# A change to a kernel

A Trainium2 kernel in Tile. Each change is traced through the code before it is run; then its result is given, and at the end why.

## The inputs

From the reference program:

~~~python
D_MODEL = 1024
BATCH = 1
SEQ = 256
DEPTH = 2
BLOCK = 128
NORM_EPS = 1e-6
SWA_WINDOW = 128
SWA_HEADS = 4
SWA_KV_HEADS = 2
SWA_HEAD_DIM = 64
CONV_WIDTH = 256
CONV_K = 3
MLA_HEADS = 4
MLA_Q_RANK = 256
MLA_KV_RANK = 128
MLA_NOPE_DIM = 64
MLA_ROPE_DIM = 32
MLA_V_DIM = 64
ROPE_THETA = 10000.0
SB_HEADS = 4
SB_HEAD_DIM = 64
GROUP_WIDTH = 256
N_GROUPS = 4
D_MIX = GROUP_WIDTH * N_GROUPS
A_Q = SWA_HEADS * SWA_HEAD_DIM
A_KV = SWA_KV_HEADS * SWA_HEAD_DIM
SB_W = SB_HEADS * SB_HEAD_DIM
IN_SIZES = (A_Q, A_KV, A_KV,
            CONV_WIDTH, CONV_WIDTH, CONV_WIDTH,
            MLA_Q_RANK, MLA_KV_RANK, MLA_ROPE_DIM,
            SB_W, SB_W, SB_W,
            D_MIX)
D_IN = int(sum(IN_SIZES))
SPLIT_IDX = [int(v) for v in np.cumsum(IN_SIZES)[:-1]]
N_META = 16
DN_HEADS = 4
DN_DK = 128
DN_DV = 128
DN_KEY = DN_HEADS * DN_DK
DN_VAL = DN_HEADS * DN_DV
CONV_W = 4
CHUNK = 64
SA_HEADS = 8
SA_DH = 64
SA_W = SA_HEADS * SA_DH
IDX_HEADS = 8
IDX_DH = 64
K_MAX = 256
def setup_inputs(seed=0):
    out = dict(first_inputs(seed))
    for name, value in second_inputs(seed + 1).items():
        if name != "x":
            out[name + "_2"] = value
    return out
def setup_inputs(seed=0):
    import zlib
    import numpy as np
    out = dict(_drawn_inputs(seed))
    spreads = {}
    factors = {'attn_sinks': 2.828,
     'conv_b': 4.582,
     'mla_q_norm': 2.947,
     'dn_norm_g_2': 8.0,
     'b_grp_2': 8.0,
     'b_rtr_2': 7.144}
    for name, (base, spread) in spreads.items():
        noise = np.random.default_rng([zlib.crc32(name.encode()), seed]).standard_normal(out[name].shape)
        drawn = base * np.exp(spread * noise) if base else spread * noise
        out[name] = __import__('jax').numpy.asarray(drawn.astype(out[name].dtype))
    for name, factor in factors.items():
        out[name] = (out[name] * factor).astype(out[name].dtype)
    return out
~~~

## The kernel

This version passes the check below. Parts that the changes do not touch are left out, as marked.

~~~python
import numpy as np
import concourse.bass as bass
import concourse.tile as tile
from concourse import mybir
F = mybir.dt.float32
FR = mybir.dt.float32r
BF = mybir.dt.bfloat16
I32 = mybir.dt.int32
AF = mybir.ActivationFunctionType
OP = mybir.AluOpType
AX = mybir.AxisListType
PSUM = bass.MemoryType.PSUM
NEG = -1.0e30
D = 1024
TM1 = 256
CAP = 64
MAIN = 64
EPS = 1e-6
WARM0 = 20
ASIDE = ({0: (0,), 1: (), 2: ()}, {1: (), 2: ()})
EARLY = (0, 0), (0, 1)
RING2 = 12, 13
FIRSTW = 3
PIECE = 512
WARM3 = 16, 16
WARM2 = 24, 10, 10
WARM1 = 8
GORD = (1, 3, 2, 0)
SEQ = (1, "conv", 3, 2, 0)
PAIRS = [*range(0, 16), *range(32, 48), *range(16, 32), *range(48, 64)]
SWAP = [(i + 16) % 32 for i in range(32)]
def _consts():
# ... lines 33 to 43 left out
    same = (j // 64) == (i // 64)
# ... lines 45 to 61 left out
    c["i32"] = np.broadcast_to(np.arange(32), (128, 32))
    c["slot"] = np.where(np.arange(128)[:, None] % 64 >= MAIN, -7, 0) + (2 * np.arange(16)[None, :] + np.arange(128)[:, None] // 64) * 512 + np.arange(128)[:, None] % 64
    freq = 10000.0 ** (-np.arange(16, dtype=np.float32) / np.float32(16))
    c["freq"] = np.broadcast_to(freq.astype(np.float32), (128, 16))
    return {k: np.ascontiguousarray(np.asarray(v, np.float32)) for k, v in c.items()}
_C = _consts()
MASKS = ["lt", "causal_neg", "window_neg", "dn_a", "dn_l", "lev1", "lev2", "lev4", "lev8", "lev16", "lev32", "lev1t", "ident"]
FIRST = ["freq", "eps6", "one", "ident"]
# ... lines 70 to 73 left out
NFIRST = sum(_COFF[_k][1] for _k in FIRST)
CONST = np.concatenate([_C[_k] for _k in _COFF], 1)
CMASK = np.concatenate([_C[_k] for _k in MASKS], 1)
# ... lines 77 to 89 left out
TT = ((0, 16), (16, 144), (144, 272))
ALPHA = float((2.0 * 2) ** 0.25)
def _cols(w, idx):
    return w[:, idx].reshape(8, 128, len(idx)).transpose(1, 0, 2).reshape(128, -1)
# ... lines 94 to 148 left out
    order = ["iq", "dk", "dq", "dv", "dz", "sk", "sq", "sv"]
# ... lines 150 to 168 left out
    w13 = np.concatenate([f("w1"), f("w3")], 3)
# ... lines 170 to 172 left out
class K:
    def __init__(self, tc, ins, outs):
        self.tc, self.nc, self.ins, self.outs = tc, tc.nc, ins, outs
        self.flip = 0
        self.ring = 4
    def c(self, name):
        o, n = _COFF[name]
        return self.cst[:, o:o + n]
    def b(self, name):
        o = MASKS.index(name) * 128
        return self.mask[:, o:o + 128]
    def ps(self, tag="ps"):
        return self.pp.tile([128, 512], F, name=tag, tag=tag, bufs=4)
    def sb(self, pool):
        def make(shape, name, dt=F, tag=None, bufs=1):
            n = int(np.prod(shape[1:])) * (2 if dt == BF else 4) * bufs
            self.rec[tag or name] = max(n, self.rec.get(tag or name, 0))
            return pool.tile(shape, dt, name=name, tag=tag or name, bufs=bufs)
        self.rec = {}
        return make
    def evac(self, out, in_, eng=None):
        nc = self.nc
        if eng is None:
            self.flip ^= 1
            eng = "a" if self.flip else "v"
        if eng == "a":
            nc.scalar.copy(out, in_)
        else:
            nc.vector.tensor_copy(out, in_)
    def setup(self, ctx):
        nc, tc = self.nc, self.tc
        self.cp = ctx.enter_context(tc.tile_pool(name="const", bufs=1))
        self.wp = ctx.enter_context(tc.tile_pool(name="wring", bufs=1))
        self.rp = ctx.enter_context(tc.tile_pool(name="resid", bufs=1))
        x = [self.rp.tile([128, 1024], F, name=f"x{t}", tag=f"h{t + 1}") for t in range(2)]
        self.pp = ctx.enter_context(tc.tile_pool(name="psum", bufs=4, space=PSUM))
        self.cst = self.cp.tile([128, CONST.shape[1]], F, name="cst")
        self.pos_i = self.cp.tile([128, 2], I32, name="pos_i")
        self.vec1 = [self.cp.tile([128, V1N], F, name=f"vec1_{l}") for l in range(2)]
        self.vec2 = [self.cp.tile([128, V2N], F, name=f"vec2_{l}") for l in range(2)]
# ... lines 213 to 218 left out
        self.h0 = self.rp.tile([128, 1024], F, name="h0", tag="h0")
        self.junk = self.cp.tile([128, 512], BF, name="junk")
        self.ident = self.c("ident")
        self.mask = self.cp.tile([128, CMASK.shape[1]], BF, name="mask")
        self.identb, self.causb, self.windb = self.b("ident"), self.b("causal_neg"), self.b("window_neg")
        self.onesb = self.cp.tile([128, 128], BF, name="onesb")
        nc.vector.memset(self.onesb, 1.0)
        self.zerob = self.cp.tile([128, 128], BF, name="zerob")
        nc.vector.memset(self.zerob, 0.0)
        self.mhalf = self.cp.tile([128, 8], F, name="mhalf")
        nc.vector.memset(self.mhalf, -0.5)
        return x
    def warm(self, n):
        p = self.ps().rearrange("p (i c) -> p i c", i=4)
        for i in range(n):
            m = self.nc.tensor.matmul(p, self.zerob, self.zerob[:, None, :].to_broadcast([128, 4, 128]), start=True, stop=True)
            self.tc.keep_in_program_order(m)
    def late(self, raw):
        nc = self.nc
        nc.sync.dma_start(self.cst[:, NFIRST:], self.ins["cst"][:, NFIRST:])
        nc.sync.dma_start(self.vec1[1], self.ins["vec1"][1])
        nc.sync.dma_start(self.h0[:16], self.ins["meta"])
        for l in range(2):
            nc.sync.dma_start(self.vec2[l], self.ins["vec2"][l])
        nc.sync.dma_start(raw, self.ins["cmask"])
        nc.vector.tensor_copy(self.mask, raw)
    def wtile(self, src, cols, k=8):
        w = self.wp.tile([128, 2048], F, name="w", tag="w", bufs=self.ring)
        self.nc.sync.dma_start(w[:, :k * cols], src)
        return w[:, :k * cols].rearrange("p (k c) -> p k c", k=k)
    def wsplit(self, sb, src, cols, k=8, tags=None, aside=0):
        nc = self.nc
        n = k * cols
        w = self.wp.tile([128, 2048], F, name="w", tag="w", bufs=self.ring)
# ... lines 253 to 268 left out
    def act_set(self, name):
        return self.tc.keep_in_program_order(self.nc.scalar.preload_act_table_set(name)).ins
    def rsqrt(self, out, in_, scale, eps, mul=1.0):
        nc = self.nc
        nc.scalar.activation(out, in_, AF.Ln, bias=self.c(eps)[:in_.shape[0]], scale=scale)
        nc.scalar.activation(out, out, AF.Exp, scale=-0.5)
    def rope_tables1(self, tmp):
        nc = self.nc
        self.cs1 = self.cp.tile([128, 2, 2, 16], F, name="cs1")
# ... lines 278 to 300 left out
    def block1(self, x):
        with self.tc.tile_pool(name="act1", bufs=1, reuse_waits="tile") as ap:
# ... lines 303 to 320 left out
    def sums1(self, sb, x, t):
        ss = sb([128, 2], "ss", bufs=2)
        for hf in range(2):
            self.nc.scalar.activation(sb([128, 512], "junkx", BF, tag="bc"), x[t][:, hf * 512:(hf + 1) * 512], AF.Square,
                                      accum_out=ss[:, hf:hf + 1])
        return ss
    def rs1(self, sb, ss, n=128, eps=EPS):
        nc = self.nc
        b = sb([128, 1], "rsb", bufs=3)[:n]
        nc.vector.tensor_scalar(b, ss[:n, 0:1], 1.0 / D, eps, op0=OP.mult, op1=OP.add)
        rs = sb([128, 1], "rs", bufs=3)[:n]
        nc.scalar.activation(rs, ss[:n, 1:2], AF.Ln, bias=b, scale=1.0 / D)
        self.rooted = nc.scalar.activation(rs, rs, AF.Exp, scale=-0.5)
        return rs
    def scale1(self, sb, x, t, first=False):
# ... lines 336 to 363 left out
    def layer1(self, l, x, sb):
# ... lines 365 to 368 left out
        V = lambda k, i=0: vec[:, V1OFF[k] + i:V1OFF[k] + i + 1]
        hh, hl = self.hx
        units = ["av", 4, 0, 1, 2, 3, 5]
# ... lines 372 to 390 left out
        def fm(u, half, p=None):
            w = unit(u)
            p = self.ps("mm")[:, :256] if p is None else p
            c = slice(half * 128, half * 128 + 128)
            for j, (a, b) in enumerate(((w[0], hh), (w[0], hl), (w[1], hh))):
                for k in range(8):
                    nc.tensor.matmul(p, a[:, k, c], b[:, k], start=j == 0 and k == 0, stop=j == 2 and k == 7)
            return p
        def tm(u, t, n):
            w = unit(u)
            p = self.ps("mm")[:, :n]
            s = slice(t * 128, (t + 1) * 128)
            for j, (a, b) in enumerate(((hh, w[0]), (hl, w[0]), (hh, w[1]))):
                for k in range(8):
                    nc.tensor.matmul(p, a[:, k, s], b[:, k], start=j == 0 and k == 0, stop=j == 2 and k == 7)
            return p
# ... lines 407 to 450 left out
        def gate(g):
            p = self.ps("mm")
            for i in range(2):
                fm(9 + g, i, p[:, i * 256:(i + 1) * 256])
                if i:
                    self.silu(sg[:, 2 * g:2 * g + 2].rearrange("p i q -> p (i q)"), p, sb([128, 512], "ge"))
                yield
            here.add(("g", g))
# ... lines 459 to 475 left out
        yh, yl = sb([128, 8, 256], "yh", FR), sb([128, 8, 256], "yl", FR)
# ... lines 477 to 491 left out
        def wait(*names):
            while not all(n in here for n in names):
                yield
# ... lines 495 to 515 left out
        def softmax(t, ps, scale, sinks):
            P = (k4("P1") if t else k2("P0")).rearrange("p (h k) -> p h k", h=4)
# ... lines 518 to 566 left out
        def attend():
# ... lines 568 to 603 left out
            for i in range(2):
                H = slice(i, 4, 2)
# ... lines 606 to 642 left out
            for hp in range(2):
                H = slice(2 * hp, 2 * hp + 2)
# ... lines 645 to 672 left out
            def c_terms(h):
                r = slice(64 * (h % 2), 64 * (h % 2) + 64)
                return [(qn[r, h // 2], kn[r, h // 2]), (qr[r, h // 2], kr[r])]
# ... lines 676 to 695 left out
            def a_terms(h):
                r = slice(64 * (h // 2), 64 * (h // 2) + 64)
                return [(aq[r, h % 2], ak[r])]
# ... lines 699 to 706 left out
        def norms():
            for g in GORD:
                yield from wait(g, ("g", g))
                finish(g)
                yield
# ... lines 712 to 718 left out
        gm = self.wp.tile([128, 2048], F, name="gm", tag="w", bufs=self.ring) if l else None
        gpost = gm[:, :1024] if l else sb([128, 1024], "gpost")
        src = self.ins["npost"]
        nc.sync.dma_start(gpost, bass.AP(tensor=src.tensor, offset=src.offset + l * 1024, ap=[[0, 128], [1, 1024]]))
        mx = [k4("mxo0"), gm[:, 1024:] if l else k4("mxo1")]
        acc = {}
        def out(t, us, groups):
            for g in groups:
                for u in us:
# ... lines 728 to 733 left out
                    for j, (a, b) in enumerate(((yh, w[0]), (yl, w[0]), (yh, w[1]))):
                        for k in (2 * g, 2 * g + 1):
                            nc.tensor.matmul(o, a[:, k, s], b[:, k], start=u % 2 == 0 and (g, j, k) == (GORD[0], 0, 2 * g),
                                             stop=u % 2 == 1 and (g, j, k) == (GORD[-1], 2, 2 * g + 1))
        def sums(t, hf, ss):
            p = acc[t, hf]
            nc.scalar.activation(self.junk, p, AF.Square, accum_out=ss[:, hf:hf + 1])
            nc.vector.tensor_mul(mx[t][:, hf * 512:(hf + 1) * 512], p, gpost[:, hf * 512:(hf + 1) * 512])
        def add(t, ss):
            rs = self.rs1(small, ss)
            for hf in range(2):
                c = slice(hf * 512, (hf + 1) * 512)
                nc.vector.scalar_tensor_tensor(x[t][:, c], mx[t][:, c], rs, x[t][:, c], op0=OP.mult, op1=OP.add)
# ... lines 747 to 765 left out
        def post():
            sums(1, 0, ssq[1])
            add(1, ssq[1])
        return post
    def silu(self, out, p, e):
        nc = self.nc
        nc.scalar.activation(e, p, AF.Exp, scale=-1.0)
        nc.scalar.activation(e, e, AF.Ln, bias=self.c("one")[:e.shape[0]])
        nc.scalar.activation(e, e, AF.Exp, scale=-1.0)
        nc.vector.tensor_mul(out, e, p)
    def rpow(self, out, in_, scale, eps):
        nc = self.nc
        n = in_.shape[0]
        nc.gpsimd.tensor_scalar(out, in_, scale, eps, op0=OP.mult, op1=OP.add)
        nc.gpsimd.tensor_tensor(out, out, self.mhalf[:n, :in_.shape[1]], op=OP.pow)
    def rows(self, dst, l, name):
        src = self.ins["rows2"]
        off = src.offset + (l * 4 + ROWS2.index(name)) * 1024
        self.nc.scalar.dma_start(dst, bass.AP(tensor=src.tensor, offset=off, ap=[[0, 128], [512, 2], [1, 512]]))
        return [dst[:, 0], dst[:, 1]]
    def turned(self, h, tiles):
        res = {}
        for t in tiles:
            n = TT[t][1] - TT[t][0]
            for q in range(2):
                p = res[t, q] = self.ps()
                for c in range(4):
                    self.nc.tensor.transpose(p[:, c * 128:c * 128 + n], h[t][:n, (4 * q + c) * 128:(4 * q + c + 1) * 128],
                                             self.ident[:n, :n])
        return res
    def transposed(self, dst, h, tiles, lo=None, eng=None, got=None):
        nc = self.nc
        for (t, q), p in (got or self.turned(h, tiles)).items():
            a, b = TT[t]
            v = p.rearrange("p (c n) -> p c n", c=4)[:, :, :b - a]
            o = dst[:, 4 * q:4 * q + 4, a:b]
            if lo is None:
                self.evac(o, v, eng)
            else:
                nc.scalar.copy(o, v)
                nc.vector.tensor_sub(lo[:, 4 * q:4 * q + 4, a:b], v, o.bitcast(F))
    def spreads(self, u, s, n, between=None):
        nc = self.nc
        nm, q = s[:n, 2:3], s[:, 3:5]
        nc.vector.tensor_scalar(nm, s[:n, 0:1], s[:n, 1:2], -1.0 / D, op0=OP.add, op1=OP.mult)
        for hf in range(2):
            nc.scalar.activation(self.junk[:n], u[hf][:n], AF.Square, bias=nm, accum_out=q[:n, hf:hf + 1])
        if between:
            between(nm)
        return nm, self.rs1(self.small, q, n, 1e-5)
    def layernorm(self, items, g, b):
        nc = self.nc
        todo = []
        def scale(o, v, n, nm, aside):
            for hf in range(2):
                if hf not in aside:
                    nc.vector.scalar_tensor_tensor(o[hf], v[hf], nm, g[hf][:n], op0=OP.add, op1=OP.mult)
# ... lines 823 to 838 left out
    def block2(self, l, h):
        from contextlib import ExitStack
        last = l == 1
        with ExitStack() as ctx:
            ap = ctx.enter_context(self.tc.tile_pool(name=f"act2_{l}", bufs=1, reuse_waits="tile"))
            h1 = self.attn2(l, h, ap, last)
        with ExitStack() as ctx:
            ap = ctx.enter_context(self.tc.tile_pool(name=f"moe_{l}", bufs=1, reuse_waits="tile"))
            post = self.moe(l, h1, ap, last)
        post()
        return h1
    def attn2(self, l, h, ap, last):
        nc = self.nc
        sb = self.sb(ap)
        for tag, w, bufs in (("d2", 512, 16), ("d2m", 64, 10), ("s272", 275, 12), ("P", 432, 2), ("PT", 384, 2), ("sv", 1536, 1),
                             ("bias1", 136, 1), ("bias2", 136, 1), ("ki", 272, 1), ("misc", 272, 1), ("sml", 48, 1), ("ex", 36, 1),
                             ("m8", 8, 4), ("whi0", 2048, 1), ("wlo0", 2048, 1), ("hh", 2176, 1),
                             ("yh", 1088, 1), ("oh", 1088, 1), ("ol", 1088, 1), ("qi", 1088, 1), ("whi1", 2048, 1),
                             ("wlo1", 2048, 1), ("hl", 2176, 1), ("zo", 2176, 1), ("skq", 2176, 1), ("qkv", 3264, 1)):
            sb([128, w], tag, bufs=bufs)
        vec = self.vec2[l]
        V = lambda k, i=0, n=1: vec[:, V2OFF[k] + i:V2OFF[k] + i + n]
        self.lg = self.cp.tile([128, 3, 36], F, name="lg", tag="lg", bufs=1)
# ... lines 862 to 868 left out
        units = [("misc", 0)] + [(n, g) for n in ("dk", "dq", "dv", "dz", "iq", "sk", "sq", "sv") for g in range(2)]
# ... lines 870 to 885 left out
        def proj(p, name, i):
            w = unit(name, i // 2)
            c = slice((i % 2) * 128, (i % 2) * 128 + (80 if name == "misc" else 128))
            for j, (a, x) in enumerate(((w[0], hh), (w[0], hl), (w[1], hh))):
                for k in range(8):
                    nc.tensor.matmul(p, a[:, k, c], x[:, k], start=j == 0 and k == 0, stop=j == 2 and k == 7)
        def fm(name, i):
            p = self.ps("mm")[:, :272]
            proj(p, name, i)
            return p
# ... lines 896 to 932 left out
        def decays():
            p = self.ps()
            for i, m in enumerate(("tri_in", "blk", "top", "bot")):
                w = self.c(m) if i < 2 else self.c(m).to_broadcast([128, 128])
                if i < 2:
                    nc.tensor.matmul(p[:16, 4 * i:4 * i + 4], w[:16, :16], gg[:16, 0], start=True, stop=True)
                nc.tensor.matmul(p[:, 8 + 8 * i:16 + 8 * i], w, gg[:, 1:3].rearrange("p t h -> p (t h)"), start=True, stop=True)
            nc.vector.tensor_copy(gc[:16, 0].rearrange("p a h -> p (a h)"), p[:16, 0:8])
            nc.vector.tensor_copy(gc[:, 1:3], p[:, 8:24].rearrange("p (a t h) -> p t a h", a=2, t=2))
            nc.scalar.activation(egl, p[:, 24:40].rearrange("p (c t h) -> p t c h", c=2, t=2), AF.Exp)
# ... lines 943 to 947 left out
        def squares(i):
            c = (4, 5, 6, 7, 0, 1, 2, 3)[i]
            sq = s272("sqk")
            nc.scalar.activation(sq, qkv[:, c], AF.Square)
            for t, (a, b) in enumerate(TT):
                nc.tensor.matmul(pss[:b - a, t * 8 + c:t * 8 + c + 1], sq[:, a:b], self.c("one"), start=True, stop=True)
# ... lines 954 to 979 left out
        q0 = 16 if last else 0
        nq = 272 - q0
        def delta():
# ... lines 983 to 1003 left out
            def tile_(t):
# ... lines 1005 to 1016 left out
                E = l4("dE")
# ... lines 1018 to 1020 left out
                DA, DL = l4("DA"), l4("DL")
# ... lines 1022 to 1030 left out
                AT, LT = DA, DL
# ... lines 1032 to 1036 left out
                X, XT = l4("dX"), l4("dXT")
# ... lines 1038 to 1048 left out
                while s <= top:
# ... lines 1050 to 1052 left out
                    M = l4("dM")
                    nc.vector.tensor_mul(M[:n, :, :n], hv(pm, n)[:n], bc(f"lev{s}"))
                    yield
                    if s < top:
# ... lines 1057 to 1061 left out
                        X = X2
# ... lines 1063 to 1067 left out
                    XT = XT2
# ... lines 1069 to 1099 left out
            S = None
            for t, (a, b) in enumerate(TT):
# ... lines 1102 to 1107 left out
                for c in range(2 if t else 1):
# ... lines 1109 to 1118 left out
                    if not (t == 2 and c == 1):
# ... lines 1120 to 1129 left out
                        S = S2
# ... lines 1131 to 1148 left out
        yh = big("yh", "yh", FR)
        oh, ol = big("oh", "oh", FR), big("ol", "ol", FR)
        def select():
            rcos, rsin = self.c("rcos"), self.c("rsin")
            def rope(dst, p):
                raw = s272("raw")
                self.evac(raw, p, "a")
                t = s272("rt")
                nc.vector.stream_shuffle(t, raw, SWAP)
                nc.vector.tensor_mul(t, t, rsin)
                nc.gpsimd.tensor_mul(raw, raw, rcos)
                nc.vector.tensor_add(dst, raw, t)
# ... lines 1161 to 1230 left out
            OFF = {0: 416, 1: 0, 2: 144}
            Pm = {}
            def probs(hd):
                hp, r = hd // 2, slice(64 * (hd % 2), 64 * (hd % 2) + 64)
                P = sb([128, 432], "P", bufs=2)
# ... lines 1236 to 1256 left out
            P = probs(0)
            for hd in range(8):
# ... lines 1259 to 1268 left out
                if hd % 2:
# ... lines 1270 to 1273 left out
                    PM = s272("PM", 32)
                    self.evac(PM[:, q0:], pm[:32, q0:272])
                PT = sb([128, 384], "PT", bufs=2)
# ... lines 1277 to 1288 left out
                P = nxt
            self.yl = yl
        order = (1, 2) if last else (1, 2, 0)
        acc = {}
# ... lines 1293 to 1306 left out
        def early():
            for t in order:
                acc[0, t] = self.ps()
                yield from out(0, t, (0,))
# ... lines 1311 to 1327 left out
        yl = self.yl
# ... lines 1329 to 1333 left out
        def logits(t):
            a, b = TT[t]
            self.transposed(hT, h, [t], eng="a")
            yield
            p = self.ps()
            for k in range(8):
                nc.tensor.matmul(p[:b - a, :36], hT[:, k, a:b], wr[:, k], start=k == 0, stop=k == 7)
            nc.vector.tensor_add(self.lg[:b - a, t], p[:b - a, :36], V("brt", 0, 36)[:b - a])
            yield
        turn = {t: logits(t) for t in order}
        us = {t: sb([128, 6], "lnu_s", bufs=3) for t in order}
        for hf in range(2):
            for t in order:
                n = TT[t][1] - TT[t][0]
                if hf:
                    acc[hf, t] = self.ps("mm")
                for i, _ in enumerate(out(hf, t, (0, 1) if hf else (1,))):
                    if hf and t == order[-1] and i == 2:
                        next(turn[1])
                p = acc[hf, t]
                c = slice(hf * 512, (hf + 1) * 512)
                nc.vector.scalar_tensor_tensor(u[t][hf][:n], h[t][:n, c], ALPHA, p[:n], op0=OP.mult, op1=OP.add,
# ... lines 1356 to 1358 left out
        with self.tc.issue_after(self.rooted.ins), self.tc.issue_after(self.normed.ins):
            for t in order:
                for _ in turn[t]:
                    pass
        self.warm(WARM3[l])
        return h
    def moe(self, l, h, ap, last):
        nc = self.nc
        sb = self.sb(ap)
        tiles = (1, 2) if last else (0, 1, 2)
        T = len(tiles)
        q0 = 16 if last else 0
        nr = RING2[l]
        seq = [0]
        def wunit(src, cols, k):
            u = seq[0]
            seq[0] += 1
            u -= FIRSTW
            if u >= 0 and u % (nr + self.ring) < nr:
                w = sb([128, 2048], f"w2r{u % (nr + self.ring)}")
            else:
                w = self.wp.tile([128, 2048], F, name="w", tag="w", bufs=self.ring)
            self.tc.keep_in_program_order(nc.sync.dma_start(w, src))
            return w.rearrange("p (k c) -> p k c", k=k)
        for i in range(nr):
            sb([128, 2048], f"w2r{i}")
        lg = self.lg[:, 3 - T:]
        part = {}
        for t in tiles:
            if t:
                hi, lo = sb([128, 1024], f"hi{t}", FR), sb([128, 1024], f"lo{t}", FR)
                nc.scalar.copy(hi, h[t])
                nc.gpsimd.tensor_sub(lo, h[t], hi.bitcast(F))
                part[t] = (hi, lo)
            else:
                m = sb([48, 1024], "hi0", FR)
                nc.gpsimd.memset(m.bitcast(F), 0.0)
                nc.scalar.copy(m[:16], h[0][:16])
                nc.gpsimd.tensor_sub(m[32:48], h[0][:16], m[:16].bitcast(F))
                part[t] = (m,)
        iota = lambda n: self.c("i32")[:, None, :n].to_broadcast([128, T, n])
        S = lambda nm, n=None, dt=F: sb([128, T] + ([n] if n else []), nm, dt)
        wide = lambda x, n: x[:, :, None].to_broadcast([128, T, n])
        def first_max(x, n, m, at, hot):
            nc.vector.tensor_reduce(m, x, axis=AX.X, op=OP.max)
            c = S(f"rcand{n}", n)
            nc.vector.tensor_tensor(c, x, m[:, :, None].to_broadcast([128, T, n]), op=OP.is_equal)
            nc.vector.scalar_tensor_tensor(c, c, -64.0, iota(n), op0=OP.mult, op1=OP.add)
            nc.vector.tensor_reduce(at, c, axis=AX.X, op=OP.min)
            nc.vector.tensor_tensor(hot, c, at[:, :, None].to_broadcast([128, T, n]), op=OP.is_equal)
# ... lines 1409 to 1416 left out
        mk, at = S("rmk", 2), S("rat", 2)
# ... lines 1418 to 1438 left out
        nc.tensor.matmul(P4[:, T], ones, sel[:, T - 1], start=False, stop=False)
        if not last:
            nc.tensor.matmul(P4[:, 0], lt[:16], sel[:16, 0], start=False, stop=False)
            nc.tensor.matmul(P4[:, 1:4], ones[:16], sel[:16, 0:1].to_broadcast([16, 3, 32]), start=False, stop=False)
# ... lines 1443 to 1452 left out
        nc.vector.scalar_tensor_tensor(code, wide(ga, 2), 8.0, at, op0=OP.mult, op1=OP.add)
        nc.vector.tensor_scalar(code, code, 512.0, 64.0 * 9 * 512 - 1, op0=OP.mult, op1=OP.add)
        rk = S("rrk", 32)
        nc.vector.scalar_tensor_tensor(rk, P4[:, :T], 1.0, sel, op0=OP.add, op1=OP.mult)
        rkm = {t: rk[:, j] for j, t in enumerate(tiles)}
        if not last:
            r2 = sb([48, 32], "rrk2")
            nc.vector.tensor_copy(r2, rk[:48, 0])
            nc.vector.tensor_copy(r2[32:48], rk[:16, 0])
            rkm[0] = r2
        rows = {0: 48, 1: 128, 2: 128}
        order = [t for t in (1, 2, 0) if t in tiles]
        def onehot(g):
            OH = {}
            for t in order:
                n = rows[t]
                OH[t] = sb([n, 4, CAP], f"OH{t}", FR)
                nc.vector.tensor_tensor(OH[t], self.c("i64")[:n, None, :].to_broadcast([n, 4, CAP]),
                                        rkm[t][:n, 4 * g:4 * g + 4, None].to_broadcast([n, 4, CAP]), op=OP.is_equal)
            return OH
        OH0 = onehot(0)
        self.count(sb, P4[:, T])
        wk = sb([128, 2, T, 32], "rwork")
# ... lines 1476 to 1479 left out
        R = sb([128, 4, 272], "rowsR")
        def spread():
            for r in range(4):
                p = self.ps()
                for j, t in enumerate(tiles):
                    a, b = TT[t]
                    n = b - a
                    src = (code if r < 2 else gate)[:n, j, r % 2:r % 2 + 1]
                    nc.tensor.matmul(p[:, a:b], src.to_broadcast([n, 128]), self.ident[:n, :n], start=j == 0, stop=j == T - 1)
                self.evac(R[:, r, q0:], p[:, q0:272])
        acc = h
        pend = []
        fresh = [True]
        sums = {t: self.small([128, 6], "lns", bufs=3) for t in tiles}
        spread2 = {}
        halves = lambda x: [x[:, :512], x[:, 512:]]
        def flush(final=False):
            for t in order:
                a, b = TT[t]
                n = b - a
                for hf in range(2):
                    p = self.ps()
                    for j, (ot, ys) in enumerate(pend):
                        for m in range(2):
                            nc.tensor.matmul(p, ot[:, a:a + 128], ys[hf][m], start=j == 0 and m == 0,
                                             stop=j == len(pend) - 1 and m == 1)
                    c = slice(hf * 512, (hf + 1) * 512)
                    if fresh[0]:
                        nc.vector.scalar_tensor_tensor(acc[t][:n, c], h[t][:n, c], ALPHA, p[:n], op0=OP.mult, op1=OP.add)
                    else:
                        nc.vector.scalar_tensor_tensor(acc[t][:n, c], acc[t][:n, c], 1.0, p[:n], op0=OP.mult, op1=OP.add,
                                                       accum_out=sums[t][:n, hf:hf + 1])
                if final:
                    spread2[t] = self.spreads(halves(acc[t]), sums[t], n)
            fresh[0] = False
            pend.clear()
        def load13(i):
            return [[wunit(self.ins["w13"][l, 2 * i + s, :, q * 2048:(q + 1) * 2048], 512, 4) for q in range(2)]
                    for s in range(2)]
        def load2(i):
            return [wunit(self.ins["w2e"][l, 2 * i + s], 1024, 2) for s in range(2)]
        for g in range(8):
            OH = onehot(g) if g else OH0
            passes = [(x, OH[t]) for t in order for x in part[t]]
            xg = sb([128, 8, 4 * CAP], "xg")
            for k in range(0, 8, 2):
                p = self.ps()
                for kk in range(2):
                    for i, (x, o) in enumerate(passes):
                        nc.tensor.matmul(p[:, kk * 256:(kk + 1) * 256], x[:, (k + kk) * 128:(k + kk + 1) * 128],
                                         o.rearrange("p e c -> p (e c)"), start=i == 0, stop=i == len(passes) - 1)
                self.evac(xg[:, k:k + 2].rearrange("p k c -> p (k c)"), p)
            def first(pr, hook=None, at=4):
                i = 2 * g + pr
                w13 = load13(i)
                ph = self.ps("mm")
                for k in range(8):
                    if k == at and hook:
                        hook()
                    for s in range(2):
                        nc.tensor.matmul(ph[64 * s:64 * s + 64], xg[:, k, (2 * pr + s) * CAP:(2 * pr + s + 1) * CAP],
                                         w13[s][k // 4][:, k % 4], start=k == 0, stop=k == 7)
                ident = self.c("slot")[:, i:i + 1]
                ot = sb([128, 272], "ot", FR, bufs=2)
                o1 = sb([128, 272], "o1")
                gs = sb([128, 2], "gs", bufs=2)
                for k in range(2):
                    nc.vector.scalar_tensor_tensor(o1[:, q0:], R[:, k, q0:], ident, R[:, 2 + k, q0:], op0=OP.is_equal,
                                                   op1=OP.mult, accum_out=gs[:, k:k + 1])
                nc.vector.tensor_add(gs[:, 0:1], gs[:, 0:1], gs[:, 1:2])
                nc.vector.tensor_scalar(o1[:, q0:], R[:, 0, q0:], ident, None, op0=OP.is_equal)
                nc.vector.scalar_tensor_tensor(ot[:, q0:272], R[:, 1, q0:], ident, o1[:, q0:], op0=OP.is_equal, op1=OP.add)
                hid = sb([128, 256], "hid", bufs=2)
                nc.scalar.activation(hid, ph[:, :256], AF.Silu)
                nc.vector.scalar_tensor_tensor(hid, hid, gs[:, 0:1], ph[:, 256:], op0=OP.mult, op1=OP.mult)
                return ot, hid
            def turn(hid):
                p = self.ps()
                for f in range(2):
                    nc.tensor.transpose(p[:, f * 128:(f + 1) * 128], hid[:, f * 128:(f + 1) * 128], self.ident)
                hidT = sb([128, 2, 128], "hidT", bufs=2)
                self.evac(hidT.rearrange("p f c -> p (f c)"), p[:, :256], "a")
                return hidT
            def second(pr, ot, hidT, hook=None):
                w2 = load2(2 * g + pr)
                ys = []
                for hf in range(2):
                    if hf and hook:
                        hook()
                    p = self.ps("mm")
                    for f in range(2):
                        for s in range(2):
                            nc.tensor.matmul(p[64 * s:64 * s + 64], hidT[:, f, 64 * s:64 * s + 64],
                                             w2[s][:, f, hf * 512:(hf + 1) * 512], start=f == 0, stop=f == 1)
                    yh = sb([128, 512], "yh", FR, bufs=4)
                    yl = sb([128, 512], "yl", FR, bufs=4)
                    nc.scalar.copy(yh, p)
                    nc.vector.tensor_sub(yl, p, yh.bitcast(F))
                    ys.append((yh, yl))
                pend.append((ot, ys))
            turned = []
            o0, h0 = first(0, spread if g == 0 else None, 7)
            o1, h1 = first(1, lambda: turned.append(turn(h0)))
            second(0, o0, turned[0], lambda: turned.append(turn(h1)))
            if g == 7:
                flush()
            second(1, o1, turned[1])
            if g == 7:
                gb = self.wp.tile([128, 2, 1024], F, name="gb", tag="w", bufs=self.ring)
                src = self.ins["rows2"]
                for i in range(2):
                    off = src.offset + (l * 4 + 2 + i) * 1024
                    nc.sync.dma_start(gb[:, i], bass.AP(tensor=src.tensor, offset=off, ap=[[0, 128], [1, 1024]]))
            if g == 7:
                self.overflow(l, tiles, sb, rkm, rows, R, part, acc, q0, sums)
                nc.scalar.copy(sb([128, 1], "oid"), pend[-1][1][1][0][:, :1].bitcast(F))
                self.act_set("natural_log_exp_and_others")
            flush(g == 7)
        def post():
            self.layernorm([(acc[t], halves(acc[t]), sums[t], TT[t][1] - TT[t][0], spread2[t], ASIDE[l][t]) for t in order],
                           halves(gb[:, 0]), halves(gb[:, 1]))
        return post
    def count(self, sb, lengths):
        nc = self.nc
        mxc = sb([128, 1], "mxc")
        nc.vector.tensor_reduce(mxc, lengths, axis=AX.X, op=OP.max)
        self.rounds = (272 - MAIN + CAP - 1) // CAP
        cmp = sb([128, 5], "cmp")
        for r in range(self.rounds):
            nc.vector.tensor_scalar(cmp[:, r:r + 1], mxc, float(MAIN + CAP * r), None, op0=OP.is_gt)
        nr = sb([128, 1], "nr")
        nc.vector.tensor_reduce(nr, cmp[:, :self.rounds], axis=AX.X, op=OP.add)
        self.nri = sb([128, 1], "nri", I32)
        nc.vector.tensor_copy(self.nri, nr)
    def overflow(self, l, tiles, sb, rkm, rows, R, part, acc, q0, sums):
        nc, tc = self.nc, self.tc
        base = sb([128, 1], "obase")
        nc.vector.memset(base, float(MAIN - CAP))
        ef = sb([128, 1], "oef")
        nrv = nc.values_load(self.nri[0:1, 0:1], min_val=0, max_val=self.rounds,
                             skip_runtime_bounds_check_because="a sum of that many comparisons")
        with tc.For_i(0, nrv, 1):
            nc.vector.tensor_scalar(base, base, float(CAP), None, op0=OP.add)
            nc.vector.memset(ef, -1.0)
            with tc.For_i(0, 32, 1) as e:
                w13 = []
                for q in range(2):
                    w = self.wp.tile([128, 2048], F, name="w", tag="w", bufs=self.ring)
                    nc.sync.dma_start(w, self.ins["w13"][l, bass.ds(e, 1), :, q * 2048:(q + 1) * 2048].rearrange("o p c -> p (o c)"))
                    w13.append(w.rearrange("p (k c) -> p k c", k=4))
                nc.vector.tensor_scalar(ef, ef, 1.0, None, op0=OP.add)
                oe = sb([128, 32], "oe")
                nc.vector.tensor_scalar(oe, self.c("i32"), ef, None, op0=OP.is_equal)
                xg = sb([128, 8, CAP], "oxg", tag="xg")
                OH = {}
                for t in tiles:
                    n = rows[t]
                    re = sb([128, 1], "ore", bufs=2)
                    scr = sb([128, 32], "oscr", bufs=2)
                    nc.vector.scalar_tensor_tensor(scr[:n], rkm[t][:n], 1.0, oe[:n], op0=OP.mult, op1=OP.mult, accum_out=re[:n])
                    nc.vector.tensor_sub(re[:n], re[:n], base[:n])
                    OH[t] = sb([n, 4, CAP], f"OH{t}", FR)[:, 0]
                    nc.vector.tensor_scalar(OH[t], self.c("s64")[:n], re[:n], None, op0=OP.is_equal)
                passes = [(x, OH[t]) for t in tiles for x in part[t]]
                for k in range(8):
                    p = self.ps()
                    for i, (x, o) in enumerate(passes):
                        nc.tensor.matmul(p[:, :CAP], x[:, k * 128:(k + 1) * 128], o, start=i == 0, stop=i == len(passes) - 1)
                    self.evac(xg[:, k], p[:, :CAP])
                ident = sb([128, 1], "oid")
                nc.vector.scalar_tensor_tensor(ident, ef, 512.0, base, op0=OP.mult, op1=OP.add)
                nc.vector.tensor_add(ident, ident, self.c("col"))
                ot = sb([128, 272], "ot", FR, bufs=2)
                o1 = sb([128, 272], "o1")
                gs = sb([128, 2], "gs", bufs=2)
                for k in range(2):
                    nc.vector.scalar_tensor_tensor(o1[:64, q0:], R[:64, k, q0:], ident[:64], R[:64, 2 + k, q0:],
                                                   op0=OP.is_equal, op1=OP.mult, accum_out=gs[:64, k:k + 1])
                nc.vector.tensor_add(gs[:64, 0:1], gs[:64, 0:1], gs[:64, 1:2])
                nc.vector.tensor_scalar(o1[:64, q0:], R[:64, 0, q0:], ident[:64], None, op0=OP.is_equal)
                nc.vector.scalar_tensor_tensor(ot[:64, q0:272], R[:64, 1, q0:], ident[:64], o1[:64, q0:], op0=OP.is_equal,
                                               op1=OP.add)
                ph = self.ps("mm")
                for k in range(8):
                    nc.tensor.matmul(ph[:64], xg[:, k], w13[k // 4][:, k % 4], start=k == 0, stop=k == 7)
                hid = sb([128, 256], "hid", bufs=2)
                w = self.wp.tile([128, 2048], F, name="w", tag="w", bufs=self.ring)
                nc.sync.dma_start(w, self.ins["w2e"][l, bass.ds(e, 1)].rearrange("o p c -> p (o c)"))
                w2 = w.rearrange("p (k c) -> p k c", k=2)
                nc.scalar.activation(hid[:64], ph[:64, :256], AF.Silu)
                nc.vector.scalar_tensor_tensor(hid[:64], hid[:64], gs[:64, 0:1], ph[:64, 256:], op0=OP.mult, op1=OP.mult)
                p = self.ps()
                for f in range(2):
                    nc.tensor.transpose(p[:, f * 64:(f + 1) * 64], hid[:64, f * 128:(f + 1) * 128], self.ident[:64, :64])
                hidT = sb([128, 2, 128], "hidT", bufs=2)
                self.evac(hidT[:, :, :64], p[:, :128].rearrange("p (f c) -> p f c", f=2))
                for hf in range(2):
                    p = self.ps("mm")
                    for f in range(2):
                        nc.tensor.matmul(p[:64], hidT[:, f, :64], w2[:, f, hf * 512:(hf + 1) * 512], start=f == 0, stop=f == 1)
                    yh = sb([128, 512], "yh", FR, bufs=4)[:64]
                    yl = sb([128, 512], "yl", FR, bufs=4)[:64]
                    nc.scalar.copy(yh, p[:64])
                    nc.vector.tensor_sub(yl, p[:64], yh.bitcast(F))
                    for t in tiles:
                        a, b = TT[t]
                        n = b - a
                        c = slice(hf * 512, (hf + 1) * 512)
                        p2 = self.ps()
                        nc.tensor.matmul(p2, ot[:64, a:a + 128], yh, start=True, stop=False)
                        nc.tensor.matmul(p2, ot[:64, a:a + 128], yl, start=False, stop=True)
                        nc.vector.scalar_tensor_tensor(acc[t][:n, c], acc[t][:n, c], 1.0, p2[:n], op0=OP.mult, op1=OP.add,
                                                       accum_out=sums[t][:n, hf:hf + 1])
def program(tc, ins, out):
    from contextlib import ExitStack
    nc = tc.nc
    with ExitStack() as ctx:
        k = K(tc, ins, None)
        x = k.setup(ctx)
        x = k.block1(x)
        h = [k.h0, *x]
        for l in range(2):
            h = k.block2(l, h)
        for t in range(2):
            for c in (slice(0, 512), slice(512, 1024)):
                nc.sync.dma_start(out[t, :, c], h[t + 1][:, c])
def kernel(**inputs):
    import concourse.bacc as bacc
    from concourse.bass_utils import run_bass_kernel_spmd
    arrays = {**host1(inputs), **host2(inputs)}
    nc = bacc.Bacc("TRN2", target_bir_lowering=False, num_devices=1, dynamic_dma_scratch_size=1024)
    ins = {n: nc.dram_tensor(n, a.shape, mybir.dt.from_np(a.dtype), kind="ExternalInput").ap() for n, a in arrays.items()}
    out = nc.dram_tensor("out", (2, 128, D), F, kind="ExternalOutput").ap()
    with tile.TileContext(nc) as tc:
        program(tc, ins, out)
    r = run_bass_kernel_spmd(nc, [arrays], core_ids=[0])
    return r.results[0]["out"].reshape(1, 256, D)
~~~

## The check

Each version is built for the chip and then run in the instruction-level simulator with its race detector on. The run must end, and the outputs must be finite and agree with the reference within bounds. A version can fail by a data race, a semaphore race, a deadlock, NaN or inf, wrong values, a read of memory that it has not written, or a refusal by the build. The simulator fills memory that was never written with NaN and refuses most reads of bytes that still belong to an earlier tile. Tile gives a tile its slot at its first write; tiles of one tag take their slots in the order in which the code first writes them, while other ready work may be reordered; a deadlock over slots is found when the kernel is built. The race detector takes semaphore waits and drains, with what follows from them, as order. Queue order serves between TensorE's matmuls and transposes, except in the row-tile case below; on another engine it does not order a compute instruction's write after an earlier compute instruction's read, whatever the distance. It also counts as data races, when nothing orders them, two engines on one PSUM bank and 32-partition quadrant, reads included; two matmuls from different row tiles of one tiling mode into one bank and quadrant; and two Pool instructions in which different Q7 cores both read or both write the same 16 partitions, the cores being counted from each operand's start partition. A wait on an engine's compute instruction covers its earlier compute instructions. Most reads of SBUF or PSUM bytes last written under another tensor's name are refused, padding included.

## Change 1, to the kernel above

~~~diff
--- before.py
+++ after.py
@@ -19,8 +19,10 @@
 WARM0 = 20
 ASIDE = ({0: (0,), 1: (), 2: ()}, {1: (), 2: ()})
 EARLY = (0, 0), (0, 1)
-RING2 = 12, 13
+RING2 = 13, 14
 FIRSTW = 3
+EXTRA = 6, 7
+LATE = 12
 PIECE = 512
 WARM3 = 16, 16
 WARM2 = 24, 10, 10
@@ -1369,19 +1371,40 @@
         T = len(tiles)
         q0 = 16 if last else 0
         nr = RING2[l]
-        seq = [0]
-        def wunit(src, cols, k):
-            u = seq[0]
-            seq[0] += 1
-            u -= FIRSTW
-            if u >= 0 and u % (nr + self.ring) < nr:
-                w = sb([128, 2048], f"w2r{u % (nr + self.ring)}")
-            else:
-                w = self.wp.tile([128, 2048], F, name="w", tag="w", bufs=self.ring)
-            self.tc.keep_in_program_order(nc.sync.dma_start(w, src))
-            return w.rearrange("p (k c) -> p k c", k=k)
         for i in range(nr):
             sb([128, 2048], f"w2r{i}")
+        units = []
+        for i in range(16):
+            a = [(self.ins["w13"][l, 2 * i + s, :, q * 2048:(q + 1) * 2048], 4) for s in range(2) for q in range(2)]
+            b = [(self.ins["w2e"][l, 2 * i + s], 2) for s in range(2)]
+            units += [a] if i % 2 == 0 else [a, ahead, b] if i % 2 else []
+            ahead = b
+        units = [x for u in units for x in u]
+        got = {}
+        slot = {EXTRA[0]: "yh", EXTRA[1]: "yl"}
+        rest = [u for u in range(len(units)) if u not in slot]
+        for i, u in enumerate(rest):
+            i -= FIRSTW
+            slot[u] = f"w2r{i % (nr + self.ring)}" if i >= 0 and i % (nr + self.ring) < nr else None
+        queue = rest[:LATE] + list(EXTRA) + rest[LATE:]
+        seq = [0]
+        def wunits(n):
+            res = []
+            for u in range(seq[0], seq[0] + n):
+                while u not in got:
+                    v = queue.pop(0)
+                    src, k = units[v]
+                    if slot[v]:
+                        w = sb([128, 2048], slot[v])
+                    else:
+                        w = self.wp.tile([128, 2048], F, name="w", tag="w", bufs=self.ring)
+                    self.tc.keep_in_program_order(nc.sync.dma_start(w, src))
+                    got[v] = w.rearrange("p (k c) -> p k c", k=k)
+                res.append(got[u])
+            seq[0] += n
+            return res
+        for n in ("yh", "yl"):
+            sb([128, 2048], n)
         lg = self.lg[:, 3 - T:]
         part = {}
         for t in tiles:
@@ -1462,11 +1485,15 @@
             rkm[0] = r2
         rows = {0: 48, 1: 128, 2: 128}
         order = [t for t in (1, 2, 0) if t in tiles]
+        def ohs():
+            if last:
+                both = self.rp.tile([128, 2, 4, CAP], FR, name="OH", tag="h0")
+                return {t: both[:, t - 1] for t in tiles}
+            return {t: sb([rows[t], 4, CAP], f"OH{t}", FR) for t in order}
         def onehot(g):
-            OH = {}
+            OH = ohs()
             for t in order:
                 n = rows[t]
-                OH[t] = sb([n, 4, CAP], f"OH{t}", FR)
                 nc.vector.tensor_tensor(OH[t], self.c("i64")[:n, None, :].to_broadcast([n, 4, CAP]),
                                         rkm[t][:n, 4 * g:4 * g + 4, None].to_broadcast([n, 4, CAP]), op=OP.is_equal)
             return OH
@@ -1513,11 +1540,7 @@
                     spread2[t] = self.spreads(halves(acc[t]), sums[t], n)
             fresh[0] = False
             pend.clear()
-        def load13(i):
-            return [[wunit(self.ins["w13"][l, 2 * i + s, :, q * 2048:(q + 1) * 2048], 512, 4) for q in range(2)]
-                    for s in range(2)]
-        def load2(i):
-            return [wunit(self.ins["w2e"][l, 2 * i + s], 1024, 2) for s in range(2)]
+        ytiles = {}
         for g in range(8):
             OH = onehot(g) if g else OH0
             passes = [(x, OH[t]) for t in order for x in part[t]]
@@ -1531,7 +1554,8 @@
                 self.evac(xg[:, k:k + 2].rearrange("p k c -> p (k c)"), p)
             def first(pr, hook=None, at=4):
                 i = 2 * g + pr
-                w13 = load13(i)
+                w = wunits(4)
+                w13 = w[:2], w[2:]
                 ph = self.ps("mm")
                 for k in range(8):
                     if k == at and hook:
@@ -1561,8 +1585,10 @@
                 self.evac(hidT.rearrange("p f c -> p (f c)"), p[:, :256], "a")
                 return hidT
             def second(pr, ot, hidT, hook=None):
-                w2 = load2(2 * g + pr)
+                w2 = wunits(2)
                 ys = []
+                if pr == 0:
+                    ytiles[g] = sb([128, 4, 512], "yh", FR), sb([128, 4, 512], "yl", FR)
                 for hf in range(2):
                     if hf and hook:
                         hook()
@@ -1571,8 +1597,7 @@
                         for s in range(2):
                             nc.tensor.matmul(p[64 * s:64 * s + 64], hidT[:, f, 64 * s:64 * s + 64],
                                              w2[s][:, f, hf * 512:(hf + 1) * 512], start=f == 0, stop=f == 1)
-                    yh = sb([128, 512], "yh", FR, bufs=4)
-                    yl = sb([128, 512], "yl", FR, bufs=4)
+                    yh, yl = (y[:, 2 * pr + hf] for y in ytiles[g])
                     nc.scalar.copy(yh, p)
                     nc.vector.tensor_sub(yl, p, yh.bitcast(F))
                     ys.append((yh, yl))
@@ -1591,7 +1616,7 @@
                     off = src.offset + (l * 4 + 2 + i) * 1024
                     nc.sync.dma_start(gb[:, i], bass.AP(tensor=src.tensor, offset=off, ap=[[0, 128], [1, 1024]]))
             if g == 7:
-                self.overflow(l, tiles, sb, rkm, rows, R, part, acc, q0, sums)
+                self.overflow(l, tiles, sb, rkm, rows, R, part, acc, q0, sums, ohs)
                 nc.scalar.copy(sb([128, 1], "oid"), pend[-1][1][1][0][:, :1].bitcast(F))
                 self.act_set("natural_log_exp_and_others")
             flush(g == 7)
@@ -1611,7 +1636,7 @@
         nc.vector.tensor_reduce(nr, cmp[:, :self.rounds], axis=AX.X, op=OP.add)
         self.nri = sb([128, 1], "nri", I32)
         nc.vector.tensor_copy(self.nri, nr)
-    def overflow(self, l, tiles, sb, rkm, rows, R, part, acc, q0, sums):
+    def overflow(self, l, tiles, sb, rkm, rows, R, part, acc, q0, sums, ohs):
         nc, tc = self.nc, self.tc
         base = sb([128, 1], "obase")
         nc.vector.memset(base, float(MAIN - CAP))
@@ -1631,14 +1656,13 @@
                 oe = sb([128, 32], "oe")
                 nc.vector.tensor_scalar(oe, self.c("i32"), ef, None, op0=OP.is_equal)
                 xg = sb([128, 8, CAP], "oxg", tag="xg")
-                OH = {}
+                OH = {t: o[:, 0] for t, o in ohs().items()}
                 for t in tiles:
                     n = rows[t]
                     re = sb([128, 1], "ore", bufs=2)
                     scr = sb([128, 32], "oscr", bufs=2)
                     nc.vector.scalar_tensor_tensor(scr[:n], rkm[t][:n], 1.0, oe[:n], op0=OP.mult, op1=OP.mult, accum_out=re[:n])
                     nc.vector.tensor_sub(re[:n], re[:n], base[:n])
-                    OH[t] = sb([n, 4, CAP], f"OH{t}", FR)[:, 0]
                     nc.vector.tensor_scalar(OH[t], self.c("s64")[:n], re[:n], None, op0=OP.is_equal)
                 passes = [(x, OH[t]) for t in tiles for x in part[t]]
                 for k in range(8):
@@ -1671,14 +1695,14 @@
                 p = self.ps()
                 for f in range(2):
                     nc.tensor.transpose(p[:, f * 64:(f + 1) * 64], hid[:64, f * 128:(f + 1) * 128], self.ident[:64, :64])
+                ys = sb([128, 2, 2, 512], "oys", FR, tag="w2r0")
                 hidT = sb([128, 2, 128], "hidT", bufs=2)
                 self.evac(hidT[:, :, :64], p[:, :128].rearrange("p (f c) -> p f c", f=2))
                 for hf in range(2):
                     p = self.ps("mm")
                     for f in range(2):
                         nc.tensor.matmul(p[:64], hidT[:, f, :64], w2[:, f, hf * 512:(hf + 1) * 512], start=f == 0, stop=f == 1)
-                    yh = sb([128, 512], "yh", FR, bufs=4)[:64]
-                    yl = sb([128, 512], "yl", FR, bufs=4)[:64]
+                    yh, yl = ys[:64, 0, hf], ys[:64, 1, hf]
                     nc.scalar.copy(yh, p[:64])
                     nc.vector.tensor_sub(yl, p[:64], yh.bitcast(F))
                     for t in tiles:
~~~

### Trace

1. The diff by hunk.
 - Constants: `RING2` goes from 12, 13 to 13, 14; `EXTRA` and `LATE` are new.
 - Head of `moe`: `wunit` becomes a table `units`, a map `slot`, a list `queue` and `wunits(n)`. Weights 6 and 7 go to tags `yh` and `yl`; both tags are declared at 2048 floats.
 - `ohs()`: in the last layer the one-hots become one tile under tag `h0` of pool `resid`.
 - `load13` and `load2` go; `first` takes four units and `second` two.
 - `ytiles[g]`: one [128, 4, 512] tile per tag and group replaces four buffers of 512.
 - `overflow`: takes `ohs`; its yh/yl become slices of `oys`, tag `w2r0`.

2. Does the new table keep the order of use? For i=0 only `a0` is added and `ahead = b0`. For i=1 the list is `[a1, b0, b1]`. Flattened: a0 = 0..3, a1 = 4..7, b0 = 8,9, b1 = 10,11, a2 = 12..15. Group 0 calls first(0), first(1), second(0), second(1), which take 4, 4, 2, 2 in that order. The last group starts at 84 and ends at 95; 16 times 6 is 96 units. Within `a`, s is the outer index and q the inner, so `w[:2], w[2:]` is indexed as `w13[s][k // 4]`, as before. The data match.

3. Which slots do the units take in layer 0? `rest` is 0..5, 8..95. Its first three entries (0, 1, 2) get ring tiles. Units 3, 4, 5 get w2r0, 1, 2; units 8..13 get w2r3..8; units 14..17 get w2r9..12; units 18..21 (i = 13..16) return to the ring; unit 22 (i = 17, modulo 17 is 0) takes w2r0. In layer 1 the modulus is 18 and w2r0..13 are cycled likewise.

4. Can the early loads deadlock? The queue is 0..5, 8..13, 6, 7, 14 and on. first(0) pops 0..3. first(1) pops 4 and 5, then needs 6, so it pops 8, 9, 10, 11, 12, 13 and 6, then 7. The six early loads go to w2r3..8, none used before in this pool, so none waits for a reader that the code writes later. Afterwards second(0) and second(1) find 8..11 in `got` and group 1 pops 14 and 15. From there a load is popped only in the call that needs it. Unit 22 reuses the slot of unit 3, whose matmuls were emitted in group 0. A middle trip is equal: unit 39 has i = 34, w2r0 again, after unit 22, read in group 1. The kept DMA order equals the order of emission, so it adds no backward edge.

5. Tags `yh` and `yl`: does the first y tile overwrite weights still in use? Unit 6 is the s=1, q=0 half and unit 7 the s=1, q=1 half, both read only by first(1) of group 0. `ytiles[0]` is made in second(0), which the code calls after first(1). Its first write `nc.scalar.copy(yh, p)` is later in the tag's order, and the slot passes on after the ph matmuls. Those matmuls need nothing from second(0); no cycle.

6. One y buffer per group instead of four: does any group need two? Group g writes slices 0, 1 (pr 0) and 2, 3 (pr 1), and `flush` reads all four pairs. `ytiles[g+1]` is first written after that flush in the code, so its slot wait names only earlier instructions. In group 7 a flush reads slices 0, 1 before second(1) writes 2, 3 of the same tile: disjoint columns. The final flush reads 2 and 3, and the `oid` copy reads `pend[-1][1][1][0]`, slice 3 of yh, which second(1) wrote. Every slice is written over all 128 partitions, since both s halves write p at 64*s. Size: 4*512*4 = 8192 bytes, equal to the declared 2048 floats.

7. The `h0` tag in the last layer. `both` is 2*4*64*4 = 2048 bytes in a 4096-byte slot. Who still reads `h0`? In `moe` with last true, `tiles` is (1, 2); `part`, `flush`, `overflow` and `post` walk only 1 and 2, and `program` stores h[1] and h[2]. Reads of `h0` in the last attention come earlier in the code, so the new tile's first write waits for them. The left-out lines of attn2 cannot place a read after its return. Both halves are written over 128 rows before the gather matmuls read them; `both[:, t - 1]` is [128, 4, 64], contiguous for `"p e c -> p (e c)"`. Each group's tile follows the reads of the preceding one, since `passes` is consumed by the xg matmuls of its own group. OH0 is made once, before group 0, and no other `h0` tile is made until onehot(1).

8. `overflow` one-hots: `o[:, 0]` is [n, 64]; layer 0 keeps rows 48, 128, 128. The tensor_scalar writes precede the matmuls. The next trip rewrites the tile; the page on Tile states that by default a loop's back edge is a full barrier with drains, and these `For_i` loops use the default, so no read is overtaken.

9. `oys` on `w2r0`: 2*2*512*4 = 8192 bytes, exact fit. The last weight under w2r0 was read by group matmuls emitted before overflow, and no later unit wants the slot. `ys[:64, 0, hf]` and `ys[:64, 1, hf]` are written by ScalarE and VectorE and then read by the two p2 matmuls on 64 rows. hf=1 touches other columns. The live `ytiles[7]` is not touched by the loop, so the pending pair survives it.

10. Ring `w` of four: `gb` holds one slot until `post`, and the loop takes three per trip. The sum is four, and the main loop's own `w` tiles do not enter it, since those tiles are all read by then; the added slots are under other tags.

11. Operand rules. The weight tiles remain F against F xg; y slices are FR against FR `ot`; the `bitcast(F)` of a slice keeps its width. PSUM tags and bank use are unchanged; no GpSimd instruction gains a PSUM operand. The Trainium skill's SBUF page takes partitions from dim 0 only, and every new slice keeps dim 0 first.

12. Space. Layer 0 grows by one 8192-byte slot. Its visible large tags: 13*8192 + 16384 + 16384 + 4096 + 3072 + 4352 + 8192 + 2176 + 1088 + 2048 + 2048 = 166336 bytes, plus a few KiB of small tiles. Layer 1: 14*8192 + 16384 + 16384 + 4352 + 8192 + 2176 + 1088 + 2048 + 2048 = 167360, without the one-hots. Ring and residual pools add 32768 and 12288, about 212000 in all. The skill gives 229376 bytes per partition on trn2, and the kernel asks for a 1024-byte DMA scratch. Some 13 to 16 KB remain for the constants, whose widths (V1N, V2N, CONST) are left out. Visible constants (mask 3328, junk 1024, two bf16 squares 512, and a cst of a few KB) fit, but the total cannot be formed.

13. Weighing. No cycle, stale read or missing write was found. The riskiest new access is the DMA of units 6 and 7 into the y slots, closed by `ytiles[g]` being created in `second`, after first(1) has emitted all reads. The remaining exposure is the unseen constant width in the space total. The forecast is a pass.

Verdict before the run: it passes the check (chance of passing: 84 in 100).

### Result

The version passed the check.

## Why change 1 passed

A near version deadlocked:

~~~text
DeadlockException: Deadlock detected!
Tile w_8104 (needed by I-8078, BassTileLoopBlock from kernel.py::1646) is waiting for a slot of tag 'w' (without tag= or offset=, a tile's tag is its name) of pool 'wring' (bufs=4); only 1 of that tag's slots is held (by gb_8065), but this control-flow block can't start until as many are free as its body uses.
If the tiles on a line above must be live at the same time, raise bufs= for their tag or give some of them another tag.
  line 1737, in kernel: with tile.TileContext(nc) as tc:
~~~

From that version to this one:

~~~diff
--- before.py
+++ after.py
@@ -1696,5 +1696,5 @@
                 for f in range(2):
                     nc.tensor.transpose(p[:, f * 64:(f + 1) * 64], hid[:64, f * 128:(f + 1) * 128], self.ident[:64, :64])
-                ys = self.wp.tile([128, 2, 2, 512], FR, name="oys", tag="w", bufs=self.ring)
+                ys = sb([128, 2, 2, 512], "oys", FR, tag="w2r0")
                 hidT = sb([128, 2, 128], "hidT", bufs=2)
                 self.evac(hidT[:, :, :64], p[:, :128].rearrange("p (f c) -> p f c", f=2))
~~~

The easiest place to break is the four-slot ring tag `w` while `overflow` runs. `gb` is taken from it before the call, by `gb = self.wp.tile([128, 2, 1024], F, name="gb", tag="w", bufs=self.ring)`, and is read only in `post`, so one slot stays held. The loop body takes two tiles for `w13` and one for `w2e`. One plus three is exactly four.

The new [128, 2, 2, 512] tile `oys` stays off that ring through `ys = sb([128, 2, 2, 512], "oys", FR, tag="w2r0")`. Its 8192 bytes fit the `w2r0` slot, whose last weight was read by group matmuls before `overflow`.

The near version differs only in that line, with `oys` under `tag="w"`. Its body then uses four slots while `gb_8065` holds one, five against `bufs=4`. The message states the deciding rule: the block "can't start until as many are free as its body uses". The count comes from the code. That deadlock arises in the build, so no program reaches a chip.

The early loads of units 6 and 7 into `yh` and `yl` hold too: `ytiles[g]` is made in `second(0)`, after `first(1)` has emitted all their readers.

The trace in hindsight. The forecast was right. Steps 9 and 10 decided it: `oys` fits the free `w2r0` slot, and `gb` plus three loop tiles makes four. 

Step 13 ranked units 6 and 7 as the riskiest access; the near version broke on the ring count that step 10 had closed in two lines. Step 12 rested on left-out constant widths: "a cst of a few KB" is a guess, and the build settles that the space suffices. Step 7 leaned partly on unprinted lines of `attn2`, closed by their place before `moe`.

To carry over. When a change gives a tile inside a Tile loop block to a shared tag, add every slot of that tag that the body uses to those held across the loop, and compare the sum with `bufs`.
